# A change to a kernel

A Trainium2 kernel in raw Bass. Each change is traced through the code before it is run; then its result is given, and at the end why.

## The inputs

From the reference program:

~~~python
D_MODEL = 1024
BATCH = 1
SEQ = 512
DEPTH = 2
DEEPNORM_ALPHA = (2 * DEPTH) ** 0.25
DEEPNORM_BETA = (8 * DEPTH) ** -0.25
LN_EPS = 1e-5
CONV_CH = D_MODEL
CONV_WIDTH = 31
SSM_INNER = D_MODEL
SSM_HEAD_DIM = 64
SSM_HEADS = SSM_INNER // SSM_HEAD_DIM
SSM_GROUPS = 2
SSM_HPG = SSM_HEADS // SSM_GROUPS
SSM_STATE = 128
SSM_CONV = 4
SSM_CHUNK = 128
SSM_XBC = SSM_INNER + 2 * SSM_GROUPS * SSM_STATE
EVEN_IN = 2 * CONV_CH + SSM_INNER + SSM_XBC + SSM_HEADS
EVEN_MIX = CONV_CH + SSM_INNER
GLA_HEADS = 4
GLA_DK_TOTAL = D_MODEL // 2
GLA_DV_TOTAL = D_MODEL
GLA_DK = GLA_DK_TOTAL // GLA_HEADS
GLA_DV = GLA_DV_TOTAL // GLA_HEADS
GLA_RANK = 16
GLA_TAU = 16.0
GLA_CHUNK = 64
ODD_IN = 2 * GLA_DK_TOTAL + 2 * GLA_DV_TOTAL + GLA_RANK
MEM_LEN = 256
XA_HEADS = 4
XA_HEAD_DIM = D_MODEL // XA_HEADS
D_FF = 4 * D_MODEL
N_EVEN = (DEPTH + 1) // 2
N_ODD = DEPTH // 2
DEPTH_2 = 1
HEAD_DIM = 64
BLOCK = 128
RMS_EPS = 1e-6
SUBLN_EPS = 1e-5
A_HEADS = 4
B_HEADS = 8
B_KV_HEADS = 2
def setup_inputs(seed=0):
    out = dict(first_inputs(seed))
    for name, value in second_inputs(seed + 1).items():
        if name != "x":
            out[name + "_2"] = value
    return out
def setup_inputs(seed=0):
    import zlib
    import numpy as np
    out = dict(_drawn_inputs(seed))
    spreads = {}
    factors = {'even_conv_b': 8.0,
     'even_conv_ln_g': 8.0,
     'even_conv_ln_b': 8.0,
     'even_ssm_conv_b': 8.0,
     'even_d_skip': 8.0,
     'even_ssm_norm_g': 8.0,
     'odd_b_gate': 5.228,
     'odd_head_norm_g': 8.0,
     'b_forget_2': 8.0,
     'lambda_q1_2': 8.0,
     'lambda_k1_2': 6.87,
     'lambda_q2_2': 5.862,
     'lambda_k2_2': 4.373,
     'subln_gain_2': 4.721,
     'sinks_2': 6.835}
    for name, (base, spread) in spreads.items():
        noise = np.random.default_rng([zlib.crc32(name.encode()), seed]).standard_normal(out[name].shape)
        drawn = base * np.exp(spread * noise) if base else spread * noise
        out[name] = __import__('jax').numpy.asarray(drawn.astype(out[name].dtype))
    for name, factor in factors.items():
        out[name] = (out[name] * factor).astype(out[name].dtype)
    return out
~~~

## The kernel

This version passes the check below. Parts that the changes do not touch are left out, as marked.

~~~python
from contextlib import ExitStack
import concourse.bass as bass
from concourse import mybir
F32 = mybir.dt.float32
F32R = mybir.dt.float32r
ALU = mybir.AluOpType
ACT = mybir.ActivationFunctionType
AX = mybir.AxisListType
P = 128
T = 512
TT = T // P
D = 1024
KC = D // P
PANEL = 256
# ... lines 15 to 32 left out
P1, P2, P5, P7, P6, P4, P3 = PRODUCTS = ("a11 b11", "a12 b21", "s1 t1", "s3 t3", "s2 t2", "a22 t4", "s4 b22")
LOADED_QUARTER = {P1: (0, 0), P2: (512, 0), P5: (0, 0), P7: (0, 512), P3: (512, 512)}
SUMMED_WEIGHT = {P5: 0, P7: 1, P6: 2, P4: 3}
QUARTERED = 3
MLP_PANELS = 4 + len(PRODUCTS)
def weight_plan():
# ... lines 39 to 56 left out
    def mlp(i):
        for q in range(4):
            add(f"mlp{i}", f"mlp_w1{i}", 0, range(q * D, (q + 1) * D, PANEL), FM)
            if q < QUARTERED:
                for kind in PRODUCTS:
# ... lines 62 to 77 left out
    mlp(1)
    base = dict(a=0, b=2048, c=3328, gm=5384)
    for n, b in enumerate("abc"):
        if b == "b":
            add("qk_b", "w_in_2q", 0, [base["b"], base["b"] + PANEL], FM)
            add("kv_b", "w_in_2", 0, [base["b"] + 512], "kv")
            rows("g_b", "w_in_2", 0, base["b"] + 768, 1)
        else:
            if b == "a":
                rows("v_a", "w_in_2", 0, base[b] + D, 1)
            add(f"qk_{b}", "w_in_2", 0, range(base[b], base[b] + D, PANEL), FM)
            if b == "c":
                rows("v_c", "w_in_2", 0, base[b] + D, 1)
            g = base[b] + D + 512 + (8 if b == "c" else 0)
            rows(f"g_{b}", "w_in_2", 0, g, 1)
        g = base["gm"] + n * D
        add(f"gm_{b}", "w_in_2", 0, range(g, g + D, PANEL), FM)
        add(f"up_{b}", f"w_up_{b}_2", 0, [0, 512], UP)
    rows("w_o", "w_o_2", 0)
    return plan
PLAN = weight_plan()
NPANEL = len(PLAN)
FIRST_PANEL = {}
for _n, _p in enumerate(PLAN):
    FIRST_PANEL.setdefault(_p[0], _n)
CHUNKS = {FM: 2, TM: 2, FM_MEM: 2, TM_MEM: 1, UP: 4, "kv": 2, RMA: 0, RMB: 4,
          P1: 0, P2: 2, P5: 2, P7: 2, P6: 0, P4: 2, P3: 2}
DVE_BLOCKS = 6
CONV_STEPS = DVE_BLOCKS // 2 * (CONV_W - 1)
SHIFTS = 4
SHIFT_W = T + 28
CHUNK0, _c = [], 0
for _n, _p in enumerate(PLAN):
    if _n == FIRST_PANEL["z"] + 2:
        CONV_CHUNK = _c
        _c += KC - DVE_BLOCKS
    CHUNK0.append(_c)
    _c += CHUNKS[_p[4]]
ROW_PIECES, _r = [], 0
for _n, _p in enumerate(PLAN):
    ROW_PIECES.append(_r)
    _r += {RMA: 2, RMB: 1, P1: 2, P2: 1, P5: 1, P7: 1, P6: 2, P4: 1, P3: 1}.get(_p[4], 0)
    if _p[4] in (P1, P6):
        _q = sum(1 for p in PLAN[:_n + 1] if p[4] == P1) % QUARTERED
        _r -= _q == 0
RAW_B12, RAW_B22, RAW_T1 = RAW_SLOTS, RAW_SLOTS + 1, RAW_SLOTS + 2
RAW_AT, LOADS, _ring = [], [], 0
for _n, _p in enumerate(PLAN):
    if _p[4] in (P7, P3):
        RAW_AT.append(RAW_B12 if _p[4] == P7 else RAW_B22)
    elif _p[4] == P5:
        RAW_AT.append(RAW_T1)
    elif _p[4] in (P6, P4):
        RAW_AT.append(RAW_AT[_n - 4])
    else:
        RAW_AT.append(_ring % RAW_SLOTS)
        _ring += 1
    if _p[4] in (P5, P7, P3):
        _early = LOADS.index(_n - PRODUCTS.index(_p[4]) - 3)
        LOADS.insert(_early + 1 + (P5, P7, P3).index(_p[4]), _n)
    elif _p[3] is not None:
        LOADS.append(_n)
# ... lines 140 to 150 stand in the diff
def unit_panel(i, q):
    return FIRST_PANEL[f"mlp{i}"] + MLP_PANELS * q + 4
def stage_chunk(name):
    return CHUNK0[FIRST_PANEL[name]]
AHEAD = dict(a=2, b=2, c=1)
def aux_plan():
    e = [("x", t, i) for t in range(TT) for i in range(2)] + [("par", i) for i in range(4)] + [("shift",)] + [("dt_rows",), ("dt",)]
    e += [("mem", j) for j in range(4)]
    def tile(c):
        return [("bc", c, q) for q in range(4)] + [("cb", c), ("xs", c, 0), ("xs", c, 1), ("bt", c)]
    e += [("acs",)] + tile(0)
    for c in range(TT):
        for g in range(2):
            e += [("yd", c, g)] + ([("yo", c, g)] if c else [])
        if c + 1 < TT:
            e += [("st", c, g) for g in range(2)] + tile(c + 1)
        e += [("yt", c, g) for g in range(2)]
    e += [("ln", "conv", i) for i in range(2)]
    def ln(name):
        return [("turn", name, k) for k in range(KC)]
    def attention(i):
        name = "x" + str(i)
        def pair(kind, hd):
            return [(name, kind, hd, j) for j in range(2)]
        def out(hd):
            return [("xpv", i, 2 * hd + j) for j in range(2)]
        return (pair("S", 0) + pair("S", 1) + pair("T", 0) + pair("T", 1) + out(0) + pair("S", 2) + out(1)
                + pair("T", 2) + pair("S", 3) + out(2) + pair("T", 3) + out(3))
    def units(name, us, ns, nt, pv=False):
        us = list(us)
        ahead = AHEAD.get(name.lower(), 1)
        out = [(name, "S", u, j) for u in us[:ahead] for j in range(ns)]
        for n, u in enumerate(us):
            turns = [(name, "T", u, j) for j in range(nt)]
            scores = [(name, "S", us[n + ahead], j) for j in range(ns)] if n + ahead < len(us) else []
            out += turns + scores if ahead == 2 else scores + turns
            if pv:
                out += [(name, "PV", u)]
            if name == "C" and u[1] < 2 and u[0] + 1 < 4:
                out += [("cb_c", 2 * u[0] + 2 + u[1])]
        return out
    def held(i):
        return [("held", i, j) for j in range(4)]
    e += ln("m0") + attention(0) + ln("a0") + held(0) + ln("f0")
    e += [("glow",), ("gate", 0), ("kend", 0)]
    for hd in range(GH):
        e += [("gate", hd + 1)] if hd + 1 < GH else []
        for t in range(TT):
            e += [("gatt", hd, t), ("gkv", hd, t, 0)] + ([("gkv", hd, t, 1)] if t + 1 < TT else [])
            e += [("go", hd, t - 1)] if t else [("gt", hd - 1, j) for j in range(2)] if hd else []
        e += [("kend", hd + 1)] if hd + 1 < GH else []
        e += [("go", hd, TT - 1)]
    e += [("gt", GH - 1, j) for j in range(2)]
    e += ln("m1") + attention(1) + ln("a1") + held(1)
    e += [("turn", "rms", t, i) for t in range(TT) for i in range(2)]
    e += units("A", [(hd, t) for hd in range(4) for t in range(TT)], 2, 1, True) + [("At", j) for j in range(4)]
    e += units("B", [(hd, t) for hd in range(4) for t in range(TT)], 2, 1, True) + [("Bt", j) for j in range(4)]
    e += [("fc_rows",), ("fc",), ("cc",), ("cb_c", 0), ("cb_c", 1)]
    e += units("C", [(pr, t) for pr in range(4) for t in range(TT)], 2, 2, True) + [("Ct", j) for j in range(4)]
    return e
AUX_PLAN = aux_plan()
AUX = {key: n for n, key in enumerate(AUX_PLAN)}
# ... lines 213 to 231 left out
def stage_end_chunk(name):
    last = max(n for n, p in enumerate(PLAN) if p[0] == name)
    return CHUNK0[last] + CHUNKS[PLAN[last][4]]
# ... lines 235 to 245 left out
def build(nc, w, out):
    with ExitStack() as ctx:
# ... lines 248 to 251 left out
            sems[name] = ctx.enter_context(nc.semaphore(name))
            return sems[name]
        raw = sb("raw", [P, RAW_SLOTS, KC, PANEL])
        w_hi = sb("w_hi", [P, W_SLOTS, KC, P], F32R)
        w_lo = sb("w_lo", [P, W_SLOTS, KC, P], F32R)
        def shared(name, shape, dt, at):
            return nc.alloc_sbuf_tensor_at(name, shape, dt, offset=at)
        x_at = nc.sbuf_base
        x_hi = sb("x_hi", [P, KC, T], F32R)
        x_lo = sb("x_lo", [P, KC, T], F32R)
        y_hi = sb("y_hi", [P, KC, T], F32R)
        y_lo = sb("y_lo", [P, KC, T], F32R)
        assert nc.sbuf_base == x_at + 4 * 4 * KC * T
        x_plain = shared("x_plain", [P, 2, KC, T], F32, x_at)
        y_plain = shared("y_plain", [P, KC * T], F32, x_at + 3 * 4 * KC * T)
        h = sb("h", [P, TT, D])
        WN = 18432
        work_at = nc.sbuf_base
        work = sb("work", [P, WN])
        assert nc.sbuf_base == work_at + 4 * WN
        memo = shared("memo", [P, 2 * KC * MEM], F32R, work_at + 4 * 10240)
        hidden_lo = shared("hidden_lo", [P, KC, T], F32R, work_at + 4 * 6144)
        s3_lo = shared("s3_lo", [P, 4, PANEL], F32R, work_at + 4 * 1024)
        par = sb("par", [P, sum(PAR_ROWS)])
        ident = sb("ident", [P, P])
        triu = sb("triu", [P, P])
        ones = sb("ones", [P, P])
        w_small = sb("w_small", [P, KC, 16])
        ws_both = sb("ws_both", [P, KC, 32], F32R)
        fold16 = sb("fold16", [32, 16])
        fold8 = sb("fold8", [16, 8])
        row16 = sb("row16", [P, 3, SH])
        cst = sb("cst", [P, 4])
        mxs = sb("mxs", [P, 3, 4])
        rs = sb("rs", [P, 3, 4])
        sm = sb("sm", [P, 20, SH])
        stats = sb("stats", [P, TT, 2, 6])
        mean_var = sb("mean_var", [P, TT, 2])
        rstd = sb("rstd", [P, 2, TT])
        lam = sb("lam", [P, 8])
        psum = [ctx.enter_context(nc.psum_tensor(f"gemm{i}", [P, 512], F32)) for i in range(GEMM_BANKS)]
        paux = [ctx.enter_context(nc.psum_tensor(f"aux{i}", [P, 512], F32)) for i in range(AUX_BANKS)]
        h_spill = nc.dram_tensor("h_spill", [P, KC * T], F32, kind="Internal").ap()
        mem_spill = nc.dram_tensor("mem_spill", [P, 2 * KC * MEM], F32R, kind="Internal").ap()
        k_spill = [nc.dram_tensor(f"k_spill{i}", [P, KC * MEM], F32, kind="Internal").ap() for i in range(2)]
        v_spill = [nc.dram_tensor(f"v_spill{i}", [P, 2 * D], F32, kind="Internal").ap() for i in range(2)]
        raw_loaded = [sem(f"raw_loaded{i}") for i in range(RAW_SLOTS + 3)]
        w_hi_ready, w_lo_ready = sem("w_hi_ready"), sem("w_lo_ready")
        chunk_done = sem("chunk_done")
        chunk_free = [sem(f"chunk_free{i}") for i in range(GEMM_BANKS)]
        aux_done = sem("aux_done")
        aux_free = [sem(f"aux_free{i}") for i in range(AUX_BANKS)]
        pieces_used = sem("pieces_used")
        row_var, row_rstd, row_xn = sem("row_var"), sem("row_rstd"), sem("row_xn")
        gain_loaded, h_full = sem("gain_loaded"), sem("h_full")
        x_ready, y_ready = sem("x_ready"), sem("y_ready")
        x_hi_done, y_hi_done = sem("x_hi_done"), sem("y_hi_done")
        act_step, dve_step, pool_step = sem("act_step"), sem("dve_step"), sem("pool_step")
        consts_ready = sem("consts_ready")
        x_loaded = [sem(f"x_loaded{t}") for t in range(TT)]
        names = ("par_loaded small_loaded rows_loaded spilled reloaded mem_loaded lam_loaded out_sent "
# ... lines 313 to 319 stand in the diff
        def area(at, *shape):
            n = 1
            for s in shape:
                n *= s
            v = work[:, at:at + n]
            if len(shape) == 2:
                v = v.rearrange("p (a b) -> p a b", b=shape[1])
            elif len(shape) == 3:
                v = v.rearrange("p (a b c) -> p a b c", b=shape[1], c=shape[2])
            return v
        par_in = area(0, 4, P)
        U = area(0, KC, T + CONV_W - 1)
        XB = area(4336, XC, T + SSM_W - 1)
        TMP = area(10516, 2, T)
        y_part = y_plain[:, :]
        mem_in = y_part[:, 0:2 * D].rearrange("p (a b) -> p a b", b=D)
        CONV_SUM = y_part[:, 0:2 * T].rearrange("p (a b) -> p a b", b=T)
        CONV_SQ = y_part[:, 2 * T:4 * T].rearrange("p (a b) -> p a b", b=T)
        CV = y_part[:, 4 * T:8 * T].rearrange("p (a b) -> p a b", b=T)
        SG = h[:, 0, :].rearrange("p (a b) -> p a b", b=T)
        SHIFTED = area(11540, 2, SHIFTS, SHIFT_W)
        SHIFT_TAPS = area(15892, 64, 32)
        SHIFT_ROWS = work[0:64, 18040:18168]
        SHIFT_COLS = area(18168, 64)
        SHIFT_MASK = area(18232, 32)
        y_mem = y_hi[:, :, :].rearrange("p a b -> p (a b)")
        MEM_HI, MEM_LO = [y_mem[:, KC * MEM * i:KC * MEM * (i + 1)].rearrange("p (a b) -> p a b", b=MEM) for i in range(2)]
        MEMO_HI, MEMO_LO = [memo[:, KC * MEM * i:KC * MEM * (i + 1)].rearrange("p (a b) -> p a b", b=MEM)
                            for i in range(2)]
        STAGE = work[:, 17408:18432]
        XS = area(11540, D)
        BT = area(12564, 2, P)
        M = area(12820, SH, P)
        XDT = area(14868, SH, SP_)
        XW = area(15892, SH, SP_)
        ST = area(16916, 2, T)
        LN = area(14848, 5, T)
        GAIN = {n: area(4096 if n == "f0" else 14848, 2, D) for n in ROW_NORMS}
        XF = [area(14336, T), area(16896, T)]
        DTR = work[0:32, 11540:12052]
        Z = h
        XQ = area(0, KC, T)
        KT = area(4096, KC, MEM)
        VM = area(6144, 2, D)
        PR = area(8192, 2, TT * MEM)
        PTX = area(10240, 2, XH, T)
        GQ = area(0, 4, T)
        GK = area(2048, 4, T)
        GVV = area(4096, 2, TT, GV)
        GG = area(6144, 2, TT, GV)
        GEB, GENB = [area(8192, T), area(12800, T)], [area(8704, T), area(13312, T)]
        GQE, GQO = [area(9216, T), area(13824, T)], [area(9728, T), area(14336, T)]
        GKT = [area(10240, TT, P), area(14848, TT, P)]
        GS = area(10752, 4, GV)
        GB = area(12288, T)
        GY = area(15360, TT, GV)
        GA = area(16640, 2, P)
        GL = area(16896, T)
        gate2 = work[0:32, 11776:12288]
        GMASK = area(17408, T)
        QK = area(0, KC, T)
# ... lines 381 to 415 left out
        def raw_value(n):
            return 16 * sum(2 if PLAN[m][4] == UP or PLAN[m][0] == "conv_in" else 4 if PLAN[m][1] == "w_in_2q" else 1
                            for m in LOADS[:LOADS.index(n) + 1] if RAW_AT[m] == RAW_AT[n])
        def raw_panel(n):
            return raw[:, RAW_AT[n], :, :]
        def raw_row(n):
            s = RAW_AT[n]
            if s == RAW_T1:
                return T1
            return QUARTERS[:, s - RAW_B12, :] if s >= RAW_B12 else raw[:, s, :, :].rearrange("p k n -> p (k n)")
# ... lines 426 to 459 left out
        def chunk_end(n):
            return CHUNK0[n] + CHUNKS[PLAN[n][4]]
        def piece(tile, s):
            return tile[:, s % W_SLOTS, :, :].rearrange("p k n -> p (k n)")
        def raw_piece(n, j):
            return raw_row(n)[:, 1024 * j:1024 * j + 1024]
# ... lines 466 to 480 left out
        def _(sp):
            def load(n):
                stage, name, row, col, kind = PLAN[n]
                s = RAW_AT[n]
                before = [m for m in LOADS[:LOADS.index(n)] if RAW_AT[m] == s]
                if before:
                    sp.wait_ge(w_lo_ready, free_at(before[-1]))
                if kind in (P5, P7, P3) and not (before and PLAN[before[-1]][0] == stage):
# ... lines 489 to 512 left out
                if kind in (RMA, RMB) or kind in PRODUCTS:
                    src = w[name][row:row + 512, col:col + 512].rearrange("(k p) n -> p k n", p=P)
                    dst = raw_row(n).rearrange("p (k n) -> p k n", n=512)
# ... lines 516 to 549 left out
            for n in LOADS[2:]:
                load(n)
                if n == 2:
                    for i, name in enumerate(("even_dt_bias", "even_a_log", "even_d_skip")):
                        sp.dma_start(row16[:, i, :], w[name].unsqueeze(0).broadcast_to([P, SH]))\
                          .then_inc(S["rows_loaded"], 16)
            for t in range(TT):
                sp.wait_ge(S["out_first"], t + 1 if t < TT - 2 else t)
                sp.wait_ge(S["out_second"], t + 1)
                sp.dma_start(out[t * P:(t + 1) * P, :], OUT[:, t, :]).then_inc(S["out_sent"], 16)
            sp.wait_ge(S["out_sent"], 16 * TT)
        @block.gpsimd
        def _(pool):
            steps = [0]
            def step(ins):
                steps[0] += 1
                ins.then_inc(pool_step, 1)
                pool.wait_ge(pool_step, steps[0])
            pool.memset(ones[:, :], 1.0)
            pool.memset(cst[:, 0:1], LN_EPS)
            pool.memset(cst[:, 1:2], RMS_EPS)
            pool.memset(ident[:, :], 0.0)
            step(pool.memset(triu[:, :], 1.0))
            step(pool.affine_select(out=ident[:, :], in_=ident[:, :], compare_op=ALU.not_equal, fill=1.0, base=0,
                                    pattern=[[-1, P]], channel_multiplier=1))
            step(pool.affine_select(out=triu[:, :], in_=triu[:, :], compare_op=ALU.is_ge, fill=0.0, base=0,
                                    pattern=[[1, P]], channel_multiplier=-1))
            pool.drain().then_inc(consts_ready, 1)
            step(pool.memset(SHIFT_ROWS, 0.0))
            for f in range(2):
                for m in range(8):
                    n = SHIFTS if m < 7 else SHIFTS - 1
                    channels = slice((DVE_BLOCKS + f) * P, (DVE_BLOCKS + f + 1) * P)
                    pool.dma_start(SHIFT_ROWS[32 * f + 4 * m:32 * f + 4 * m + 4, 0:32 * n]
                                   .rearrange("g (s c) -> g s c", c=32),
                                   w["even_conv_w"][4 * m:4 * m + n, channels].rearrange("s (g c) -> g s c", c=32))\
                        .then_inc(S["shift_weights"], 16)
            pool.memset(SHIFTED[96:128, :, :, SHIFT_W - 1:SHIFT_W], 0.0).then_inc(S["shift_ready"], 1)
            for f in range(2):
                chunk_read(pool, stage_chunk("conv_in") + 2 * (DVE_BLOCKS + f))
                for i in range(SHIFTS):
                    for g in range(4):
                        n = SHIFT_W if i < SHIFTS - 1 else SHIFT_W - 1
                        pool.dma_start(SHIFTED[32 * i:32 * i + 32, f, g, 0:n],
                                       U[32 * g:32 * g + 32, DVE_BLOCKS + f, i:i + n]).then_inc(S["shift_loaded"], 16)
            aux_read(pool, "mem", 3)
            pool.dma_start(mem_spill, y_mem).then_inc(S["mem_spilled"], 16)
            def load_memo():
                pool.dma_start(memo[:, :], mem_spill).then_inc(S["memo_loaded"], 16)
            def full_rows(n):
                name = ROW_NORMS[n]
                pool.wait_ge(gain_loaded, 32 * (n + 1))
                wait_aux(pool, ("turn", name, KC - 1))
                for t in range(TT):
                    for half in range(2):
                        cols = slice(512 * half, 512 * half + 512)
                        pool.tensor_tensor(h[:, t, cols], h[:, t, cols], GAIN[name][:, 0, cols], ALU.mult)\
                            .then_inc(h_full, 1)
                        pool.wait_ge(h_full, 16 * n + 4 * t + 2 * half + 1)
                        pool.tensor_tensor(h[:, t, cols], h[:, t, cols], GAIN[name][:, 1, cols], ALU.add)\
                            .then_inc(h_full, 1)
# ... lines 611 to 632 stand in the diff
            full_rows(0)
            wait_aux(pool, ("xpv", 0, KC - 1))
            load_memo()
            for q in range(QUARTERED):
                weight_sums(0, q)
            pool.wait_ge(w_lo_ready, 2 * (unit_panel(0, QUARTERED - 1) + len(PRODUCTS)))
            load_memo()
            full_rows(2)
            wait_aux(pool, ("gt", GH - 1, 1))
            load_memo()
            pool.wait_ge(S["o_ready"], GH)
            step(pool.iota(R, [[1, T]], base=-384, channel_multiplier=-1, allow_small_or_imprecise_dtypes=True))
            step(pool.affine_select(out=R, in_=R, compare_op=ALU.is_ge, fill=NEG, base=384,
                                    pattern=[[-1, T]], channel_multiplier=1))
            step(pool.tensor_copy(RB, R[:, 256:512]))
            step(pool.affine_select(out=RB[:, 0:P], in_=RB[:, 0:P], compare_op=ALU.is_ge, fill=NEG, base=-1,
                                    pattern=[[1, P]], channel_multiplier=-1))
            pool.drain().then_inc(consts_ready, 1)
            full_rows(3)
            for q in range(QUARTERED):
                weight_sums(1, q)
        @block.tensor
        def _(pe):
            at = dict(panel=0, chunk=0, aux=0, gate=0, mem=0, dst=None)
            def next_chunk():
                c = at["chunk"]
                if c >= GEMM_BANKS:
                    pe.wait_ge(chunk_free[c % GEMM_BANKS], c // GEMM_BANKS)
                at["chunk"] += 1
                return psum[c % GEMM_BANKS]
            def next_aux(*key):
                a = at["aux"]
                assert AUX_PLAN[a] == key, (AUX_PLAN[a], key)
                if a >= AUX_BANKS:
                    pe.wait_ge(aux_free[a % AUX_BANKS], a // AUX_BANKS)
                at["aux"] += 1
                return paux[a % AUX_BANKS]
            def w_ready(upto):
                pe.wait_ge(w_lo_ready, upto)
            def product3(dst, a_hi, a_lo, b_hi, b_lo, first, last):
                pe.matmul(dst, a_hi, b_hi, start=first, stop=False)
                pe.matmul(dst, a_hi, b_lo, start=False, stop=False)
                return pe.matmul(dst, a_lo, b_hi, start=False, stop=last)
            def gemm(stage, hi, lo, ready=None, panels=None, wide=None):
                n0 = at["panel"]
                n1 = n0 + panels if panels else n0 + sum(1 for p in PLAN if p[0] == stage)
                seen = [0]
                def operand(k):
                    if ready is not None and k >= seen[0]:
                        ready(k)
                        seen[0] = k + 1
                if wide:
                    dst = [None] * 4
                    early = [(i, k) for i in range(4) for k in range(4)]
                    if wide == "columns":
                        early.sort(key=lambda v: v[1])
                    for i, k in early + [(i, k) for i in range(4) for k in range(4, KC)]:
                        operand(k)
                        if k == 0:
                            w_ready(2 * n0 + i + 1)
                            dst[i] = next_chunk()
                        s = (2 * n0 + i) % W_SLOTS
# ... lines 695 to 698 left out
                for n in range(n0 + 2 if wide else n0, n1):
                    kind = PLAN[n][4]
                    assert PLAN[n][0] == stage
# ... lines 702 to 751 left out
            def gemm_rows(stage, hi, lo, ready=None, halves=2, normed=0, between=None, pauses=1, late=False,
                          begun=None):
                n0 = at["panel"]
# ... lines 755 to 763 left out
                for half in range(halves):
                    n = n0 + 2 * half
                    assert PLAN[n][0] == stage and PLAN[n][4] == RMA
# ... lines 767 to 790 left out
                at["panel"] = n0 + 2 * halves
# ... lines 792 to 798 left out
            def turn_rows(name, src):
                n = ROW_NORMS.index(name)
# ... lines 801 to 815 left out
            def column_ready(name, k):
                pe.wait_ge(x_ready, KC * ROW_NORMS.index(name) + k + 1)
# ... lines 818 to 889 left out
            def memory_steps(count):
                for _ in range(count):
                    n, half = FIRST_PANEL["xk0"] + at["mem"] // 2, at["mem"] % 2
                    key = PLAN[n][4] == FM_MEM
# ... lines 894 to 1055 left out
            def quarter_products(i, q, held):
                n0 = at["panel"]
                u = quarter_unit(n0)
                for kind in PRODUCTS:
                    n = n0 + PRODUCTS.index(kind)
                    assert PLAN[n][4] == kind
                    a = kind.split()[0]
                    if kind in held:
                        dst = held[kind]
                        if q == 0:
                            dst[:] = [next_aux("held", i, 2 * (kind == P6) + t) for t in range(2)]
                    else:
                        dst = [next_chunk() for _ in range(2)]
                    for j in range(2):
                        w_ready(2 * n + j + 1)
                        part = a if a in ("a11", "s3") else f"{a} {j + 1}"
                        pe.wait_ge(S["hidden_low"], len(HIDDEN_LOW) * u + HIDDEN_LOW.index(part) + 1)
# ... lines 1073 to 1088 left out
                at["panel"] = n0 + len(PRODUCTS)
            def mlp(i):
                held = {P1: [None, None], P6: [None, None]}
# ... lines 1092 to 1260 left out
            def turn_tokens(t):
                pe.wait_ge(row_xn, TT * ROW_NORMS.index("f1") + t + 1)
# ... lines 1263 to 1347 left out
            for t in range(TT):
                ins = summed_columns(dst[:, 8 * t:8 * t + 8], NC[0:16, t * P:(t + 1) * P], fold8[:, :])
            ins.then_inc(aux_done, 1)
            gemm_rows("g_c", x_hi, x_lo, halves=1)
            chunk_read(pe, stage_end_chunk("v_c") - 1)
            pe.wait_ge(S["log_ready"], GH + 1)
            dst = next_aux("cc")
            for t in range(TT):
                for s in range(t + 1):
                    ins = pe.matmul(dst[:, 8 * t:8 * t + 8], (triu if s == t else ones)[:, :], sm[:, s, 0:8],
                                    start=(s == 0), stop=(s == t))
            ins.then_inc(aux_done, 1)
            def scores_c(u):
                pr, t = u
                for g in range(2):
                    a = 64 * g
                    pe.matmul(next_aux("C", "S", u, g)[:, 0:(t + 1) * P], QK[a:a + 64, pr, t * P:(t + 1) * P],
                              QK[a:a + 64, 4 + pr, 0:(t + 1) * P], start=True, stop=True).then_inc(aux_done, 1)
            def turns_c(u, dst, g):
                e = unit_slot("c", u)
                for kt in range(u[1] + 1):
                    ins = turn(dst[:, kt * P:(kt + 1) * P], EX[:, e, g, kt * P:(kt + 1) * P])
                return ins
            def values_c(u, dst):
                pr, t = u
                for g in range(2):
                    s = slice((2 * pr + g) * 64, (2 * pr + g) * 64 + 64)
                    for kt in range(t + 1):
                        ins = pe.matmul(dst[:, 64 * g:64 * g + 64], pair_weights(u, g)[:, kt * P:(kt + 1) * P],
                                        BV[:, kt, s], start=(kt == 0), stop=(kt == t))
                return ins
            def key_sums(hd):
                dst = next_aux("cb_c", hd)
                for t in range(TT):
                    ins = turn(dst[:, t * P:(t + 1) * P], sm[:, 4 + t, hd:hd + 1].broadcast_to([P, P]))
                ins.then_inc(aux_done, 1)
            def next_key_sums(u):
                if u[1] < 2 and u[0] + 1 < 4:
                    key_sums(2 * u[0] + 2 + u[1])
            aux_read(pe, "cc")
            key_sums(0)
            key_sums(1)
            units("c", [(pr, t) for pr in range(4) for t in range(TT)], scores_c, turns_c, values_c, next_key_sums)
            turned_output("Ct", "c", 2)
            gemm_rows("w_o", x_hi, x_lo,
                      ready=lambda k: pe.wait_ge(x_ready, KC * 5 + UP_ORDER.index(k) + 1))
            assert at["panel"] == NPANEL and at["aux"] == len(AUX_PLAN)
        @block.scalar
        def _(act):
            at = dict(step=0, split=0, gate=0, ln=0, sq=0, high=0)
            def step(ins):
                at["step"] += 1
                ins.then_inc(act_step, 1)
                act.wait_ge(act_step, at["step"])
            def product_done(n):
                i, q = (0 if PLAN[n][0] == "mlp0" else 1), quarter_unit(n) % QUARTERED
                if q == QUARTERED - 1:
                    act.wait_ge(aux_done, AUX[("held", i, 1 + 2 * (PLAN[n][4] == P6))] + 1)
                else:
                    act.wait_ge(pieces_used, ROW_PIECES[n] + 2)
            def split_chunk():
                s = at["split"]
# ... lines 1410 to 1416 stand in the diff
                        done = (s - W_SLOTS) // 2
                        if PLAN[done][4] in (FM, FM_MEM):
                            act.wait_ge(chunk_done, CHUNK0[done] + (s % 2) + 1)
                        elif PLAN[done][4] == UP:
                            act.wait_ge(chunk_done, CHUNK0[done] + 2 * (s % 2) + 2)
                        elif PLAN[done][4] == RMA:
                            act.wait_ge(pieces_used, ROW_PIECES[done] + s % 2 + 1)
                        elif PLAN[done][4] == RMB and s % 2 == 0:
                            act.wait_ge(pieces_used, ROW_PIECES[done] + 1)
                        elif PLAN[done][4] in PRODUCTS and s % 2 == 0:
                            act.wait_ge(pieces_used, ROW_PIECES[done] + 1)
                        elif PLAN[done][4] in (P1, P6):
                            product_done(done)
                        else:
                            act.wait_ge(chunk_done, chunk_end(done))
                    if PLAN[n][4] in (RMA, RMB) or PLAN[n][4] in PRODUCTS:
                        act.activation(piece(w_hi, s), raw_piece(n, s % 2), ACT.Copy).then_inc(w_hi_ready, 1)
                    else:
                        act.activation(w_hi[:, s % W_SLOTS, :, :],
                                       raw_panel(n)[:, :, (s % 2) * P:(s % 2 + 1) * P],
                                       ACT.Copy).then_inc(w_hi_ready, 1)
                    at["split"] += 1
            def split_to(panel):
                while at["split"] < min(2 * panel + 2, 2 * NPANEL):
                    split_chunk()
            def split_more():
                split_to(at["split"] // 2)
            def split_chunks(upto):
                while at["split"] < min(upto, 2 * NPANEL):
                    split_chunk()
            def rows_split(stage, base=0, half=0, normed=0):
                split_chunks(2 * (FIRST_PANEL[stage] + base + 2 * half) + (7 - normed if half else 7))
            def operand_hi(dst, src, done, scale=1.0):
                act.activation(dst, src, ACT.Identity, scale=scale).then_inc(done, 1)
            def square(dst, k, src):
                if k >= 2:
                    act.wait_ge(S["sum_in"], at["sq"] - 1)
                act.activation(dst[:, k % 2, :], src, ACT.Square).then_inc(S["sq_ready"], 1)
                at["sq"] += 1
            def conv_squares(f):
                if f < DVE_BLOCKS:
                    act.wait_ge(S["conv_sum"], f + 1)
                else:
                    chunk_read(act, CONV_CHUNK + f - DVE_BLOCKS)
                square(CONV_SQ, f, U[:, f, CONV_W - 1:])
            def logs():
                act.preload_act_table_set("natural_log_exp_and_others")
            def normalised(dst, gain, bias, func=ACT.Identity, eps=0, rms=False, after=None, more=True,
                           beside=None):
                n = at["ln"]
                if more:
                    split_more()
                logs()
                act.wait_ge(S["ln_var"], n + 1)
                step(act.activation(LN[:, 2, :], LN[:, 1, :], ACT.Ln, bias=cst[:, eps:eps + 1]))
                act.activation(LN[:, 2, :], LN[:, 2, :], ACT.Exp, scale=-0.5).then_inc(S["ln_rstd"], 1)
                at["ln"] += 1
                for k in range(KC):
                    act.wait_ge(S["ln_xn"], KC * n + k + 1)
                    if rms:
                        act.activation(dst(k), LN[:, 3 + k % 2, :], func, scale=gain(k)).then_inc(S["h_ready"], 1)
                    else:
# ... lines 1479 to 1490 left out
            def load_gain(name):
                n = ROW_NORMS.index(name)
# ... lines 1493 to 1495 left out
            def row_scale(name, t):
                act.wait_ge(row_var, TT * ROW_NORMS.index(name) + t + 1)
# ... lines 1498 to 1837 left out
            def quarter_hidden(i, q):
                first = FIRST_PANEL[f"mlp{i}"] + MLP_PANELS * q
                n0 = unit_panel(i, q)
                u = quarter_unit(n0)
                hidden = 32 * i + KC * q
                def high(name):
                    if name in ("a11", "a2 1", "a2 2"):
                        act.wait_ge(S["hid_relu"], hidden + {"a11": 4, "a2 1": 6, "a2 2": 8}[name])
                    else:
                        act.wait_ge(S["hidden_sum"], len(HIDDEN_SUMS) * u + HIDDEN_SUMS.index(name) + 1)
                    assert at["high"] == len(HIDDEN_HIGH) * u + HIDDEN_HIGH.index(name)
                    at["high"] += 1
                    act.activation(high_at(name), plain_at(name), ACT.Copy).then_inc(S["hidden_high"], 1)
                def negate(kind):
                    n = n0 + PRODUCTS.index(kind)
                    act.wait_ge(raw_loaded[RAW_AT[n]], raw_value(n))
                    for half in range(2):
                        if kind == P2:
                            act.wait_ge(w_lo_ready, 2 * n + half + 1)
                        act.activation(raw_piece(n, half), raw_piece(n, half), ACT.Copy, scale=-1.0)\
                           .then_inc(S["negated"], 1)
                for k in range(KC):
# ... lines 1860 to 1867 left out
                    elif k == 4:
                        high("s3")
                        negate(P7)
# ... lines 1871 to 1876 left out
                split_chunks(2 * n0 + 4)
                high("s1 2")
                split_chunks(2 * n0 + 5)
                high("s2 2")
                split_chunks(2 * n0 + 6)
                product_done(n0)
                high("s4 1")
                split_chunks(2 * n0 + 7)
                high("s4 2")
                negate(P2)
                split_chunks(2 * n0 + 2 * len(PRODUCTS))
# ... lines 1888 to 2206 left out
        def _(dve):
# ... lines 2208 to 2212 left out
            def split_chunk():
                s = at["split"]
                if s < 2 * NPANEL:
                    dve.wait_ge(w_hi_ready, s + 1)
                    if PLAN[s // 2][4] in (RMA, RMB) or PLAN[s // 2][4] in PRODUCTS:
                        dve.tensor_tensor(piece(w_lo, s), raw_piece(s // 2, s % 2), piece(w_hi, s).bitcast(F32),
                                          ALU.subtract).then_inc(w_lo_ready, 1)
                    else:
                        half = slice((s % 2) * P, (s % 2 + 1) * P)
                        dve.tensor_tensor(w_lo[:, s % W_SLOTS, :, :], raw_panel(s // 2)[:, :, half],
                                          w_hi[:, s % W_SLOTS, :, :].bitcast(F32), ALU.subtract)\
                           .then_inc(w_lo_ready, 1)
# ... lines 2225 to 2317 left out
            def normal_row(name, t):
                dve.wait_ge(row_rstd, TT * ROW_NORMS.index(name) + t + 1)
# ... lines 2320 to 2323 left out
            def columns(name, ks, beside=lambda k: None):
                r = ROW_NORMS.index(name) * KC
# ... lines 2326 to 2632 left out
            def product_rows(i, q, kind):
                n = unit_panel(i, q) + PRODUCTS.index(kind)
                sums = area(SUMS_AT[i], 2, 2, T)
                for t in range(2):
                    c = CHUNK0[n] + t
                    bank = wait_chunk(dve, c)
                    if kind in (P5, P7):
                        v = sums[:, int(kind == P7), t, :]
# ... lines 2641 to 2645 left out
                    v = h[:, t + 2 * (kind == P4), (T if kind == P3 else 0):(D if kind == P3 else T)]
                    sign = ALU.subtract if kind == P4 else ALU.add
# ... lines 2648 to 2651 left out
            def held_rows(i, t):
# ... lines 2653 to 2657 left out
                for kind in (P2, P5, P7, P4, P3):
                    chunk_read(dve, CHUNK0[n + PRODUCTS.index(kind)] + t)
# ... lines 2660 to 2672 left out
            def quarter_hidden(i, q):
                first = FIRST_PANEL[f"mlp{i}"] + MLP_PANELS * q
                n0 = unit_panel(i, q)
                u = quarter_unit(n0)
                hidden = 32 * i + KC * q
                def sum_of(name):
# ... lines 2679 to 2681 left out
                    t0, t1 = slice(0, PANEL), slice(PANEL, T)
                    out, a, b, sign = {"s1": (HIDDEN[:, j, t1], HIDDEN[:, j, t1], HIDDEN[:, j2, t1], ALU.add),
                                       "s2": (HIDDEN[:, j, t0], HIDDEN[:, j, t1], HIDDEN[:, j, t0], ALU.subtract),
                                       "s3": (S3, HIDDEN[:, j, t0], HIDDEN[:, j, t1], ALU.subtract),
                                       "s4": (HIDDEN[:, j2, t0], HIDDEN[:, j2, t0], HIDDEN[:, j, t0], ALU.subtract)}[name[:2]]
                    n = len(HIDDEN_SUMS) * u + HIDDEN_SUMS.index(name)
                    assert at["hsum"] == n
                    if name[:2] in ("s2", "s4"):
                        dve.wait_ge(S["hidden_sum"], n)
                    if name[:2] == "s4":
                        dve.wait_ge(S["hidden_low"], len(HIDDEN_LOW) * u + HIDDEN_LOW.index("a12" + name[2:]) + 1)
                    dve.tensor_tensor(out, a, b, sign).then_inc(S["hidden_sum"], 1)
                    at["hsum"] += 1
                def low(name):
                    source = "a2" + name[3:] if name[:3] in ("a12", "a22") else name
                    dve.wait_ge(S["hidden_high"], len(HIDDEN_HIGH) * u + HIDDEN_HIGH.index(source) + 1)
                    assert at["hlow"] == len(HIDDEN_LOW) * u + HIDDEN_LOW.index(name)
                    at["hlow"] += 1
                    dve.tensor_tensor(low_at(name), plain_at(name), high_at(name).bitcast(F32), ALU.subtract)\
                       .then_inc(S["hidden_low"], 1)
# ... lines 2702 to 2711 left out
                for k in range(KC):
                    split_chunks(2 * first + k + 4)
                    if k == 0 and q:
                        product_rows(i, q - 1, P3)
# ... lines 2716 to 2737 left out
                split_chunks(2 * n0 + 4)
                low("s1 2")
                sum_of("s4 2")
                split_chunks(2 * n0 + 5)
                low("s2 2")
                low("a22 2")
                split_chunks(2 * n0 + 6)
                low("s4 1")
                split_chunks(2 * n0 + 7)
                low("s4 2")
                split_chunks(2 * n0 + 8)
                if q == 0:
                    dve.wait_ge(h_full, 16 * (3 * i + 2))
                product_rows(i, q, P2)
                split_chunks(2 * n0 + 9)
                product_rows(i, q, P5)
                split_chunks(2 * n0 + 10)
                split_chunks(2 * n0 + 11)
                product_rows(i, q, P7)
                split_chunks(2 * n0 + 14)
                split_chunks(2 * n0 + 16)
                product_rows(i, q, P4)
            def mlp(i):
# ... lines 2761 to 2764 left out
                for k in range(KC):
                    split_to(FIRST_PANEL[st] + MLP_PANELS * q + k // 2 + 1)
                    if k == 0:
                        product_rows(i, q - 1, P3)
# ... lines 2769 to 2929 left out
            for n_, b in enumerate("abc"):
                B = b.upper()
                for stage in (f"qk_{b}", f"kv_{b}", "" if b == "a" else f"v_{b}", f"g_{b}"):
# ... lines 2933 to 2942 left out
                    if stage in FIRST_PANEL:
                        for n in range(FIRST_PANEL[stage], len(PLAN)):
                            if PLAN[n][0] == stage:
# ... lines 2946 to 3079 left out
                for i, f in enumerate(UP_ORDER):
                    n0 = FIRST_PANEL[f"up_{b}"]
                    dve.wait_ge(S["gate_ready"], KC * n_ + i + 1)
                    c = CHUNK0[n0] + i
# ... lines 3084 to 3141 left out
~~~

## The check

Each version is built for the chip and then run in the instruction-level simulator with its race detector on. The run must end, and the outputs must be finite and agree with the reference within bounds. A version can fail by a data race, a semaphore race, a deadlock, NaN or inf, wrong values, a read of memory that it has not written, or a refusal by the build. The simulator fills memory that was never written with NaN and refuses most reads of bytes that still belong to an earlier tile.

## Change 1, to the kernel above

~~~diff
--- before.py
+++ after.py
@@ -140,11 +140,11 @@
 def free_at(n):
     kind = PLAN[n][4]
     if kind == P1:
-        return 2 * (n + PRODUCTS.index(P4)) + 1
+        return 2 * (n + PRODUCTS.index(P4) + 1)
     if kind == P2:
         return 2 * (n - 1 + PRODUCTS.index(P4) + 1)
     if kind == P7:
-        return 2 * (n - 3 + PRODUCTS.index(P6)) + 1
+        return 2 * (n - 3 + PRODUCTS.index(P6) + 1)
     return 2 * (n + 1)
 def quarter_unit(n):
     return sum(1 for p in PLAN[:n + 1] if p[4] == P1) - 1
@@ -313,7 +313,7 @@
                  "a_ready ws_ready gained out_rstd rms_rstd final_loaded first_half out_first out_second dt_abs dt_soft dta_ready seg_ready dte_ready decay_ready skip_ready m_ready xdt_ready xw_ready state_ready "
                  "conv_sum xbc_conv xbc_ready gated ssm_rstd y_gated sq_ready sum_in ln_var ln_rstd ln_xn "
                  "conv_first shift_weights shift_loaded shift_ready xbc_first mem_spilled memo_loaded k_out v_out kv_loaded h_ready ln_hi hid_relu unit_max unit_exp p_ready log_ready b_ready eb_ready qkt_ready  "
-                 "negated weight_sum hidden_sum hidden_high hidden_low "
+                 "negated weight_sum_1 weight_sum_2 hidden_sum hidden_high hidden_low "
                  "gla_rstd o_ready lam_sum lam_ready ya_rstd y_squared gate_ready y_tm_ready c_abs c_soft merged_ready").split()
         S = {n: sem(n) for n in names}
         block = ctx.enter_context(nc.Block())
@@ -611,22 +611,28 @@
             def weight_sums(i, q):
                 n0 = unit_panel(i, q)
                 u = quarter_unit(n0)
-                b11, b21, t1, b12, b22 = (raw_row(n0 + PRODUCTS.index(kind)) for kind in (P1, P2, P5, P7, P3))
+                b11, b21, t1, b12, b22 = ([raw_piece(n0 + PRODUCTS.index(kind), half) for half in range(2)]
+                                          for kind in (P1, P2, P5, P7, P3))
+                summed = (S["weight_sum_1"], S["weight_sum_2"])
                 def landed(kind):
                     n = n0 + PRODUCTS.index(kind)
                     pool.wait_ge(raw_loaded[RAW_AT[n]], raw_value(n))
                 landed(P5)
-                pool.wait_ge(S["negated"], 4 * u + 2)
-                pool.dma_start(t1, b12, accum_op=ALU.add).then_inc(S["weight_sum"], 16)
+                for half in range(2):
+                    pool.wait_ge(S["negated"], 4 * u + half + 1)
+                    pool.dma_start(t1[half], b12[half], accum_op=ALU.add).then_inc(summed[half], 16)
                 landed(P3)
-                pool.wait_ge(S["weight_sum"], 64 * u + 16)
-                pool.dma_start(b12, b22, accum_op=ALU.add).then_inc(S["weight_sum"], 16)
-                pool.wait_ge(w_lo_ready, 2 * (n0 + PRODUCTS.index(P1) + 1))
-                pool.wait_ge(S["weight_sum"], 64 * u + 32)
-                pool.dma_start(b11, b12, accum_op=ALU.add).then_inc(S["weight_sum"], 16)
-                pool.wait_ge(S["negated"], 4 * u + 4)
-                pool.wait_ge(S["weight_sum"], 64 * u + 48)
-                pool.dma_start(b21, b11, accum_op=ALU.add).then_inc(S["weight_sum"], 16)
+                for half in range(2):
+                    pool.wait_ge(summed[half], 64 * u + 16)
+                    pool.dma_start(b12[half], b22[half], accum_op=ALU.add).then_inc(summed[half], 16)
+                for half in range(2):
+                    pool.wait_ge(w_lo_ready, 2 * (n0 + PRODUCTS.index(P1)) + half + 1)
+                    pool.wait_ge(summed[half], 64 * u + 32)
+                    pool.dma_start(b11[half], b12[half], accum_op=ALU.add).then_inc(summed[half], 16)
+                for half in range(2):
+                    pool.wait_ge(S["negated"], 4 * u + 3 + half)
+                    pool.wait_ge(summed[half], 64 * u + 48)
+                    pool.dma_start(b21[half], b11[half], accum_op=ALU.add).then_inc(summed[half], 16)
             pool.wait_ge(S["mem_spilled"], 16)
             pool.wait_ge(S["reloaded"], 16)
             load_memo()
@@ -1410,7 +1416,7 @@
                 if s < 2 * NPANEL:
                     n = s // 2
                     if PLAN[n][4] in SUMMED_WEIGHT:
-                        act.wait_ge(S["weight_sum"], 64 * quarter_unit(n) + 16 * SUMMED_WEIGHT[PLAN[n][4]] + 16)
+                        act.wait_ge(S[f"weight_sum_{s % 2 + 1}"], 64 * quarter_unit(n) + 16 * SUMMED_WEIGHT[PLAN[n][4]] + 16)
                     else:
                         act.wait_ge(raw_loaded[RAW_AT[n]], 16 if s == 0 else raw_value(n))
                     if s >= W_SLOTS:
~~~

### Trace

**Step 1. Hunks in order.**
- `free_at`: for P1 the threshold goes from `2 * (n + 5) + 1` to `2 * (n + 6)`. For P7 it goes from `2 * (n - 3 + 4) + 1` to `2 * (n - 3 + 5)`. Both are counts of `w_lo_ready`, used by SP loads.
- `names`: `weight_sum` is replaced by `weight_sum_1` and `weight_sum_2`.
- `weight_sums`: each of the four accumulating DMAs becomes two, over `raw_piece(n, 0)` and `raw_piece(n, 1)`, with one semaphore per half. The waits on `negated` and on P1's `w_lo_ready` become per half.
- ACT `split_chunk`: a summed panel waits on `weight_sum_{s % 2 + 1}` at the old value.

**Step 2. Names, shapes and legality.** `raw_piece(n, j)` is `raw_row(n)[:, 1024 * j:1024 * j + 1024]`, defined in `build` ahead of the block functions, so it is visible to the pool. `raw_row` yields a ring slot flattened to 8*256 = 2048 columns, `T1`, or a row of `QUARTERS`. All three are already sliced this way by ACT and DVE for panels in `PRODUCTS`. The halves are columns 0..1023 and 1024..2047, 4096 bytes per partition each, disjoint. The Trainium skill ties accumulation during a DMA to the GpSimd queue, and these still issue from there, fp32 to fp32. The `names` list is 76 long after the change, and the other families add a few dozen against the 256 semaphores on the core, of which some are reserved. A use of the old `S["weight_sum"]` in omitted lines would be a missing key; none is printed, and the three printed kinds of use are all renamed.

**Step 3. Do the semaphore values add up?** Per unit each half receives four increments of 16, so 64, and `64 * u` remains the right base. Unit u = 0, half 0: t1 reaches 16, b12 waits 16 and reaches 32, b11 waits 32 and reaches 48, b21 waits 48 and reaches 64. Unit 2 runs 128 to 192; the last unit, u = 5, runs 320 to 384. ACT's thresholds are 64u + 16 (P5), + 32 (P7), + 48 (P6), + 64 (P4), the same order as the sums.

Could two DMAs on one semaphore be in flight, letting partial counts mix? Within a unit, every sum on a half waits for that half's preceding full count before issue. Across units, the first sum of u + 1 waits `negated` ≥ 4(u+1) + half + 1. ACT makes that increment only after `split_chunks(2 * n0 + 2 * len(PRODUCTS))` of unit u, whose two P4 chunks waited on 64u + 64 of both semaphores. One DMA per semaphore at any time, so each wait has one meaning.

**Step 4. Sum 1, `t1[half] += b12[half]`.** `landed(P5)` covers T1. ACT's `negate(P7)` waits for b12's load, then increments `negated` to 4u + 1 for half 0 and 4u + 2 for half 1. The pool waits `4 * u + half + 1`. While half 0's DMA reads b12 columns 0..1023, ACT may be rewriting 1024..2047; the bytes are disjoint. P5 chunk s = 2n0 + 4 reads T1 half 0 after `weight_sum_1`, and s = 2n0 + 5 reads half 1 after `weight_sum_2`. The index `s % 2` agrees with `raw_piece(n, s % 2)`.

**Step 5. Sum 2, `b12[half] += b22[half]`.** It overwrites what sum 1 reads; `pool.wait_ge(summed[half], 64 * u + 16)` requires that half's sum 1 to have landed. Half 1 of sum 1 may still be running when half 0 of sum 2 starts, on other columns. `landed(P3)` stands ahead of both. P7 chunks read t3 after + 32 of their own half.

**Step 6. Sum 3, `b11[half] += b12[half]`.** The old wait was for both P1 chunks. Now half 0 waits `w_lo_ready` ≥ 2·nP1 + 1 and half 1 waits 2·nP1 + 2. DVE posts chunk s as count s + 1, and s = 2·nP1 reads b11 half 0. DVE's subtraction follows `w_hi_ready`, so ACT's read is over too. P1's second chunk may be reading columns 1024..2047 while half 0 is accumulated, without overlap. Concurrent P7 split reads of b12 are reads against a read.

**Step 7. Sum 4, `b21[half] += b11[half]`.** `negate(P2)` waits `2 * n + half + 1` on `w_lo_ready`, so P2's chunk of that half is split; it then posts 4u + 3 and 4u + 4. The pool waits `4 * u + 3 + half` and 64u + 48. P6 chunks only read b11 beside it. Each P4 chunk waits for + 64 of its half.

**Step 8. Does a reload now overwrite a half still in use?** This is where splitting a semaphore bites: one chunk no longer vouches for the whole row.
- P7's slot (b12) is last read by sum 3. The P6 chunks, s = 2·nP1 + 8 and + 9, vouch for halves 0 and 1. The new threshold 2(nP1 + 5) = 2·nP1 + 10 needs both; the old 2·nP1 + 9 by itself would have left half 1 uncovered.
- P1's slot (b11) is last read by sum 4. The P4 chunks are s = 2·nP1 + 10 and + 11; the new value is 2·nP1 + 12, both.
- P2's slot: `2 * (n - 1 + 5 + 1)` is the same 2·nP1 + 12, already both.
- P5's T1: 2(nP5 + 1), both P5 chunks, each behind its sum 1.
- P3's b22: 2(nP3 + 1), after the P4 chunks in ACT order, hence after sum 2.
P6 and P4 have no load of their own (`LOADED_QUARTER` lacks them), so `before[-1]` for those slots is P1 or P2. Every reuse is covered.

**Step 9. Can the later thresholds or finer waits form a cycle?** SP is in order. P1's and P7's successors now wait for one more chunk. P4's second chunk needs `weight_sum_2`, the loads of its own unit and a free piece slot. P5, P7 and P3 are inserted in `LOADS` after panel nP1 - 3, ahead of P1 and P2, so the unit's loads precede any reuse. With 11 panels per quarter, the next unit's P7 load sits after panel nP1 + 8, and P6's chunks need nothing behind that. DVE splits P4 half 0, runs `product_rows(i, q, P7)`, then half 1; that needs only PE's P7 product, whose weights are already split.

On the pool, half 0 precedes half 1 in each group. ACT's order is `negate(P7)`, P5 chunks (+16), P7 chunk 0 (`weight_sum_1` + 32), `negate(P2)`, then the rest. Sums 1 and 2 need no `negate(P2)`, and sum 3 needs only P1's chunks, so P7 chunk 0 is released before `negate(P2)` is due. `load_memo` after mlp0 still waits through P3 of the last unit. No cycle.

**Step 10. Weighing.** Nothing printed fails. The values are the same additions cut at column 1024. The riskiest new access is the SP reload of b12 or b11 against half 1 of sums 3 and 4, closed by `2 * (n - 3 + PRODUCTS.index(P6) + 1)` and `2 * (n + PRODUCTS.index(P4) + 1)`. The residual risk is an unseen line tied to the old semaphore. The forecast is that the check passes.

Verdict before the run: it passes the check (chance of passing: 93 in 100).

### Result

The version passed the check.

## Why change 1 passed

A near version failed with a data race:

~~~text
RaceCondition: Single-core race (core 0)
WRITE(raw) without proper synchronization with prior op READ(raw) that updates weight_sum_2 to 64, but this WRITE only waited on weight_sum_2 >= 48. Both are SDMA packets (numbered per (queue, engine) ring, over the whole run, in the order their producers registered them): prior is packets on SWDGE queue 0 (qPoolDynamic) engines 0,1,2,3,4,5,6,7,8,9,10,11,12,13,14,15 (#58 on engine 0); current is packets on HWDGE queue of SP (qSPDynamicHW) engines 0,1,2,3,4,5,6,7,8,9,10,11,12,13,14,15 (#82 on engine 0): different DMA queues, and nothing but a waited semaphore orders packets across queues. Remed [cut]
[cut]
~~~

From that version to this one:

~~~diff
--- before.py
+++ after.py
@@ -141,9 +141,9 @@
     kind = PLAN[n][4]
     if kind == P1:
-        return 2 * (n + PRODUCTS.index(P4)) + 1
+        return 2 * (n + PRODUCTS.index(P4) + 1)
     if kind == P2:
         return 2 * (n - 1 + PRODUCTS.index(P4) + 1)
     if kind == P7:
-        return 2 * (n - 3 + PRODUCTS.index(P6)) + 1
+        return 2 * (n - 3 + PRODUCTS.index(P6) + 1)
     return 2 * (n + 1)
 def quarter_unit(n):
~~~

The place most easily broken is SP's reload of a weight slot while half 1 of a sum still reads it. With one semaphore, the first P4 chunk's wait on `weight_sum` at 64u + 64 covered the whole row, so `2 * (n + PRODUCTS.index(P4)) + 1` was enough in the passing kernel. After the split, that chunk waits only on `weight_sum_1`.

In the near version the P1 threshold is 2n + 11, met once P4 chunk 0 is split. By then P6 chunk 1 has waited for `weight_sum_2` at 48, but nothing has waited for 64. The message gives those values: a READ of `raw` on the Pool queue that raises `weight_sum_2` to 64, against an SP WRITE that waited only for 48. In unit 0 the increment to 64 belongs to `b21[1] += b11[1]`; the overwritten slot is likely b11. `2 * (n + PRODUCTS.index(P4) + 1)` is 2n + 12 and takes in P4 chunk 1, which waited for 64.

P7's old value by itself has the same gap, counted from the code: P6 chunk 0 vouches only for `weight_sum_1`, and `weight_sum_2` is known only to 32; but in `LOADS` SP's reload of P2's slot comes ahead of b12's and already waits for 2·nP1 + 12. Its new value covers half 1 too. No run with that pair alone is shown.

The rule is in the message, that only a waited semaphore orders packets across queues, and the Trainium skill's DMA page agrees: dependent DMAs are ordered by a wait on the full completion count.

On a chip. No chip run of this version is shown, and a pass in the simulator leaves that open.

The trace in hindsight. The forecast was right. Step 8 decided it: it asked whether one chunk still vouches for a whole row and recounted P7's value as 2·nP1 + 10 and P1's as 2·nP1 + 12, each needing the second chunk. It named half 1 as what P7's old value by itself would leave uncovered; the near version's message shows the like gap, likely for P1's slot. The pass on the simulator settles step 9's doubt about a cycle and step 2's about a leftover use of the old name. Step 9 rested partly on left-out lines: the body of DVE's `split_chunks` and the middle of the two `quarter_hidden` functions.

To carry over. When one completion semaphore is split into one per half, recount every slot-reuse threshold that relied on a single chunk's wait: the reload must now follow a wait, a chunk's or its own, that covers the last DMA reading each half.
